# A change to a kernel

A Trainium2 kernel in raw Bass. Each change is traced through the code before it is run; then its result is given, and at the end why.

## The inputs

From the reference program:

~~~python
D_MODEL = 1024
BATCH = 1
SEQ = 256
DEPTH = 1
DEC_BATCH = 8
DEC_SEQ = 1
PAST_LEN = 1024
PAGE_SIZE = 128
HEAD_DIM = 64
A_HEADS = 8
A_WIDTH = A_HEADS * HEAD_DIM
A_DECAY_RANK = 64
A_ICLR_RANK = 64
A_GATE_RANK = 128
A_GN_EPS = 64e-5
B_HEADS = 8
B_KV_HEADS = 2
B_GROUP = B_HEADS // B_KV_HEADS
B_WIDTH = B_HEADS * HEAD_DIM
KV_WIDTH = B_KV_HEADS * HEAD_DIM
CMP_BLOCK = 32
CMP_HIDDEN = 128
SEL_BLOCK = 64
SEL_RATIO = SEL_BLOCK // CMP_BLOCK
TOP_N = 16
WINDOW = 512
Q_BLOCK = 128
FORCE_SCORE = 1e4
N_BUCKETS = 32
MAX_EXACT = N_BUCKETS // 2
MAX_DISTANCE = 1024
N_EXPERTS = 32
TOP_K = 4
D_FF = 1024
SWIGLU_ALPHA = 1.702
SWIGLU_LIMIT = 7.0
MOE_CHUNK = 128
NORM_EPS = 1e-6
NEG_INF = -1e30
A_COLS = (A_WIDTH, A_WIDTH, A_WIDTH, A_DECAY_RANK, A_ICLR_RANK, A_GATE_RANK)
A_PROJ = 3 * A_WIDTH + A_DECAY_RANK + A_ICLR_RANK + A_GATE_RANK
B_PROJ = B_WIDTH + 6 * KV_WIDTH + 3 * B_HEADS
GATE_PROJ = 2 * D_MODEL
MIX_COLS = (A_PROJ, B_PROJ, GATE_PROJ)
~~~

The reference program's inputs, by name, type and shape:

~~~text
x_prompt: float32 [1, 256, 1024]
x_sample: float32 [8, 1, 1024]
cache_cmp_kv: float32 [1, 80, 128, 2, 2, 64]
cache_sel_kv: float32 [1, 80, 128, 2, 2, 64]
state_win_kv: float32 [1, 8, 512, 2, 2, 64]
state_rwkv: float32 [1, 8, 8, 64, 64]
state_rwkv_shift: float32 [1, 8, 1792]
page_table: int32 [8, 8]
norm_attn: float32 [1, 1024]
w_in: float32 [1, 1024, 5144]
mu_shift: float32 [1, 1792]
w0: float32 [1, 512]
w_decay_up: float32 [1, 64, 512]
a0: float32 [1, 512]
w_iclr_up: float32 [1, 64, 512]
w_gate_up: float32 [1, 128, 512]
k_k: float32 [1, 512]
k_a: float32 [1, 512]
r_k: float32 [1, 8, 64]
ln_x_w: float32 [1, 512]
ln_x_b: float32 [1, 512]
pe_cmp_k: float32 [1, 32, 64]
pe_cmp_v: float32 [1, 32, 64]
w_cmp_k1: float32 [1, 2048, 128]
w_cmp_k2: float32 [1, 128, 64]
w_cmp_v1: float32 [1, 2048, 128]
w_cmp_v2: float32 [1, 128, 64]
rel_bias: float32 [32, 8]
w_br_a: float32 [1, 512, 1024]
w_br_b: float32 [1, 512, 1024]
w_out: float32 [1, 1024, 1024]
norm_ffn: float32 [1, 1024]
w_router: float32 [1, 1024, 32]
b_router: float32 [1, 32]
w_up: float32 [1, 32, 1024, 2048]
b_up: float32 [1, 32, 2048]
w_down: float32 [1, 32, 1024, 1024]
b_down: float32 [1, 32, 1024]
norm_final: float32 [1024]
~~~

## The kernel

This version passes the check below. Parts that the changes do not touch are left out, as marked.

~~~python
import math
from contextlib import ExitStack
import numpy as np
import concourse.bass as bass
from concourse import mybir
F32 = mybir.dt.float32
BF16 = mybir.dt.bfloat16
I32 = mybir.dt.int32
U32 = mybir.dt.uint32
ALU = mybir.AluOpType
ACT = mybir.ActivationFunctionType
AX = mybir.AxisListType.X
P = 128
D = 1024
KD = D // P
TP, TS = 256, 8
T = TP + TS
TILES = [(0, P), (P, P), (TP, TS)]
HD = 64
AP_COLS = 1792
NA_T = AP_COLS // P
QT, KVT, GT, MT = 14, 18, 24, 25
NT = 41
CH = 64
NORM_EPS, GN_EPS = 1e-6, 64e-5
NPAGE, PAGE, NB = 8, 128, 8
# ... lines 27 to 33 left out
SLOTS = 64
# ... lines 35 to 78 left out
def build(nc, a, o, scratch):
    ctx = ExitStack()
    with ctx:
        stage_sems = []
        def sem(name, lasting=False):
            s = nc.alloc_semaphore(name)
            if not lasting:
                stage_sems.append(s)
            return s
# ... lines 88 to 98 left out
        def stepper(eng, chain):
            def step(ins, signal=None):
# ... lines 101 to 103 left out
                eng.wait_ge(s.sem, s.n)
            return step
        act_chain, dve_chain, pool_chain = (Signal(n + "_step", lasting=True) for n in ("act", "dve", "pool"))
        psum = ctx.enter_context(nc.psum_tensor("bank", [P, 8, 512], F32))
        banks = [psum[:, i, :] for i in range(8)]
# ... lines 109 to 114 left out
        after = P
# ... lines 116 to 132 left out
        DEAD = -(-(BASE + 4 * (NT - MT + 12) * T + 4 * 4 * HD) // LINE) * LINE
# ... lines 134 to 160 left out
        gT, qT, yaT = sb(front, "gates_T", [P, NT - MT, T]), sb(front, "q_T", [P, 4, T]), sb(front, "yaT", [P, 4, T])
        C = {"gate": sb(front, "rw_gate", [P, 4, T]), "out_st": sb(front, "state_out", [P, 4, HD])}
        pT = sb(front, "pT", [P, MT - 4, T])
        kvtok = sb(front, "kvtok", [P, 3, 768])
# ... lines 165 to 168 left out
        outs = Signal("outputs_written", lasting=True)
# ... lines 170 to 175 left out
        def cmp_weights(sp, dst, late, done, paced=False):
            for i, name in enumerate("kv"):
                for g, gs in enumerate(halves_of):
                    if paced and i + g:
                        sp.wait_ge(done, 16 * (2 * i + g))
                    sp.dma_start(dst[gs, i], a[f"w_cmp_{name}1"][0][1024 * late:1024 * late + 1024, :].rearrange("(r d) n -> d r n", d=HD)).then_inc(done, 16)
        halves_of = (slice(0, HD), slice(HD, P))
        def state_rows(t, u):
            c0 = HD // 2 * HD * (u // 2)
            return t.rearrange("b h i j -> (b h) (i j)")[u % 2::2, c0:c0 + HD // 2 * HD]
        def filled(bank, n):
            for _ in range(n):
# ... lines 188 to 199 stand in the diff
            C["raw"] = [z.rearrange("p (t c) -> p t c", t=2) for z in (xf[:, 0:2048], late[:, 0:2048])]
            C["w_in"], C["idx_ok"] = sem("cmp_w_in", True), sem("block_rows_ready", True)
            C["raw_in"] = [sem(f"blocks_in{i}", True) for i in range(8)]
# ... lines 203 to 207 left out
            with ExitStack() as st:
                ps = sb(st, "shifted", [P, NA_T, T])
                ar = sb(st, "rw_at_rt", [P, 2, 4, T])
                q = {"gate": C["gate"], "k2": sb(st, "rw_k2", [P, 4, T])}
# ... lines 212 to 220 left out
        def project(ps, ar, q, wc, av, br, vt, ktt, r, k, v):
            with nc.Block() as block, ExitStack() as st:
                hT = C["hT"]
# ... lines 224 to 227 left out
                later = C["w1"][:].rearrange("p a b c -> p (a b c)")
# ... lines 229 to 231 left out
                omm, mp = sb(st, "one_minus_mu", [P, NA_T]), sb(st, "prev_times_mu", [P, NA_T, TS])
                smc = sb(st, "sample_columns", [P, 6, 4 * TS])
                sample_cols = lambda i: smc[:, i, :].rearrange("p (b m) -> p m b", m=4)
                flat = lambda z: z[:].rearrange("p a b c -> p (a b c)")
                shift_rows = flat(av)[0:TS, 0:AP_COLS]
# ... lines 237 to 247 left out
                w_in = [sem(f"w_in{i}") for i in range(3)]
# ... lines 249 to 254 left out
                kvp, kv_ok, shp, sh_ok = sem("kv_turned"), sem("kv_ready"), sem("shift_turned"), sem("shift_ready")
# ... lines 256 to 265 left out
                hA = kvtok[:].rearrange("p a b -> p (a b)")[:, 0:KD * T].rearrange("p (k t) -> p k t", k=KD)
                attn_gain, eps, all_ones = sb(st, "attn_gain", [P, KD]), sb(st, "norm_eps", [P, 1]), sb(st, "all_ones", [P, P])
                diag, scale = sb(st, "scale_diag", [P, T]), sb(st, "token_scale", [P, T])
# ... lines 269 to 271 left out
                def _(sp):
                    sp.dma_start(masks[:, 0:P], a["c_masks"][:, 0:P]).then_inc(id_in, 16)
                    sp.dma_start(x[0:TS, 2, :], a["x_sample"][:, 0, :]).then_inc(x_in[2], 16)
                    sp.dma_start(x[:, 0, :], a["x_prompt"][0, 0:P, :]).then_inc(x_in[0], 16)
                    sp.dma_start(x[:, 1, :], a["x_prompt"][0, P:TP, :]).then_inc(x_in[1], 16)
                    for g, ts in enumerate(groups):
# ... lines 278 to 287 left out
                            sp.wait_ge(proj, sum(len(ts2) for ts2 in groups[:g - 2]))
                        sp.dma_start(w[:, g % 3, :, 0:n],
                                     a["w_in"][0][:, c_of(ts[0]):c_of(ts[0]) + n].rearrange("(k p) n -> p k n", p=P)).then_inc(w_in[g % 3], 16)
                    for t in range(2):
# ... lines 292 to 306 stand in the diff
                    for name, n in (("norm_attn", 8), ("mu_shift", 14), ("w0", 4), ("a0", 4), ("k_k", 4), ("k_a", 4), ("r_k", 4)):
                        src = a[name][0].flatten() if len(a[name].shape) > 2 else a[name][0]
                        pool.dma_start(rows[PRM[name]:PRM[name] + n, :], src.rearrange("(r c) -> r c", c=P)).then_inc(prm_in, 16)
                    for kc in range(KD):
                        if kc == 0:
# ... lines 312 to 314 left out
                        nc.gpsimd.tensor_tensor(hT[:, kc, :], hA[:, kc, :], scale[:], ALU.mult).then_inc(hT_ok, 1)
# ... lines 316 to 322 left out
                    pool.wait_ge(w_in[last % 3], 16 * (last // 3 + 1))
                    pool.dma_start(o["win_s"][0, :, 0:511].rearrange("b (u v) a g d -> b u (v a g d)", u=7),
# ... lines 325 to 327 left out
                def _(act):
# ... lines 329 to 341 left out
                    def rooted(i, t):
                        n = TILES[t][1]
                        act.wait_ge(sq, i + 1)
                        nc.scalar.activation(ss[0:n, t:t + 1], ss[0:n, t:t + 1], ACT.Sqrt, bias=eps[0:n, 0:1], scale=1.0 / D).then_inc(root, 1)
                    act.wait_ge(ag_in, 16)
                    for kc in range(1, KD, 2):
                        act.wait_ge(hTp, kc + 1)
                        nc.scalar.activation(hA[:, kc, 0:TP], banks[turn_bank[kc % 4]][:, 0:TP], ACT.Copy, scale=attn_gain[:, kc:kc + 1]).then_inc(hA_a, 1)
# ... lines 350 to 356 left out
                    def evicted(lo, hi):
                        for i in range(lo, hi):
# ... lines 359 to 362 left out
                    def lora_out(i):
# ... lines 364 to 370 left out
                        else:
                            ins = nc.scalar.activation(q["gate"][:, m, :], src, ACT.Copy)
                        ins.then_inc(lev, 1)
                    act.wait_ge(ps_ok.sem, 2)
                    nc.scalar.activation(act_in[0:64, 0, :], ps[0:64, 12, :], ACT.Tanh).then_inc(lin, 1)
# ... lines 376 to 391 left out
                    nc.scalar.activation(ar[:, 1, :, 0:TP], cum[:, :, 0:TP], ACT.Exp, scale=-decay).then_inc(exps, 1)
                    nc.scalar.activation(q["bt"][:, :, 0:TP], cum[:, :, 0:TP], ACT.Exp, scale=decay).then_inc(exps, 1)
                    nc.scalar.activation(ar[:, 0, :, 0:TP], ar[:, 0, :, 0:TP], ACT.Exp, scale=-decay).then_inc(exps, 1)
                    nc.scalar.activation(sample_cols(0), sig[:, :, TP:T], ACT.Exp, scale=-decay).then_inc(exps, 1)
                    evicted(17, 25)
                    for i, dst in enumerate((vt, av[:, :, 0, :], br[:, :, 0, :], ktt)):
# ... lines 398 to 400 left out
                        nc.scalar.activation(dst[:, 8:16, :], banks[aux[(2 * i + 1) % 4]].rearrange("p (c f) -> p c f", f=HD), ACT.Copy).then_inc(tk_a, 1)
                @block.vector
                def _(dve):
# ... lines 404 to 411 left out
                    tt_(hA[:, :, TP:T], banks[7][:, NA_T * TS:(NA_T + KD) * TS].rearrange("p (k t) -> p k t", t=TS),
                        attn_gain[:].unsqueeze(2).to_broadcast([P, KD, TS]), ALU.mult).then_inc(hA_d, 1)
                    for kc in range(0, KD, 2):
                        dve.wait_ge(hTp, kc + 1)
                        nc.vector.tensor_scalar(hA[:, kc, 0:TP], banks[turn_bank[kc % 4]][:, 0:TP], attn_gain[:, kc:kc + 1], None, ALU.mult).then_inc(hA_d, 1)
# ... lines 417 to 422 left out
                    nc.vector.tensor_copy(scale[:], banks[1][:, 0:T]).then_inc(sc_ok, 1)
                    dve.wait_ge(sc_ok, 1)
                    def evicted_raw(lo, hi):
                        for i in range(lo, hi):
                            dve.wait_ge(proj, i + 1)
                            tt_(tile_of(tiles[i]), banks[2 + i % 4][:, 0:T], scale[:], ALU.mult).then_inc(evict, 1)
# ... lines 429 to 483 left out
                    for i in range(6):
                        dve.wait_ge(kvp, i + 1)
                        n = TILES[i // 2][1]
                        nc.vector.tensor_copy(kvtok[0:n, i // 2, 384 * (i % 2):384 * (i % 2) + 384], banks[aux[i % 4]][0:n, 0:384]).then_inc(kv_ok, 1)
# ... lines 488 to 492 left out
                    for i, dst in enumerate((vt, av[:, :, 0, :], br[:, :, 0, :], ktt)):
# ... lines 494 to 496 left out
                        nc.vector.tensor_copy(dst[:, 0:8, :], banks[aux[(2 * i) % 4]].rearrange("p (c f) -> p c f", f=HD)).then_inc(tk_d, 1)
                @block.tensor
                def _(pe):
# ... lines 500 to 507 left out
                    def raw_ready(kc):
                        pe.wait_ge(*((hA_a, kc // 2 + 1) if kc % 2 else (hA_d, kc // 2 + 2)))
# ... lines 510 to 528 left out
                    def projected(lo, hi):
                        for i in range(lo, hi):
# ... lines 531 to 533 left out
                            if j == groups[g][0]:
                                pe.wait_ge(w_in[g % 3], 16 * (g // 3 + 1))
# ... lines 536 to 539 left out
                            for kc in range(KD):
                                if i == 0:
                                    raw_ready(kc)
                                mm = mmul(banks[2 + i % 4][0:n, 0:T], w[:, g % 3, kc, c:c + n], (hA if i < RAW else hT)[:, kc, :], start=(kc == 0), stop=(kc == KD - 1))
# ... lines 544 to 575 left out
                    for i in range(6):
# ... lines 577 to 579 left out
                        else:
                            pe.wait_ge(kv_ok, i - 3)
# ... lines 582 to 584 left out
                    pe.wait_ge(kv_ok, 3)
                    pe.wait_ge(smc_ok, 5)
                    for i in range(6):
                        for u in range(4):
                            g, gs = u % 2, halves_of[u % 2]
                            c0, n = (HD * g, HD) if i < 5 else (HD * g + HD // 2 * (u // 2), HD // 2)
                            mm = mmul(banks[aux[2]][32 * u:32 * u + 32, HD * i:HD * i + n], smc[gs, i, :], ident[gs, c0:c0 + n],
# ... lines 592 to 594 left out
                    for i, src in enumerate((v, ar[:, 0], sig, ia)):
                        for tt in range(2):
# ... lines 597 to 600 left out
                            else:
                                pe.wait_ge(kv_ok, (5, 6, 0, 4)[2 * i + tt])
# ... lines 603 to 608 left out
        def rwkv_chunks(ar, q, bk, wc, av, br, vt, ktt, r, v):
            with nc.Block() as block, ExitStack() as st:
# ... lines 611 to 615 left out
                Dg = gT[:].rearrange("p a b -> p (a b)")[:, 0:16 * HD].rearrange("p (a b) -> p a b", b=HD)
# ... lines 617 to 624 left out
                dg_ok, mtd, mt_ok, rt_ok = Signal("decay_diag_ready"), sem("transition_done"), sem("transition_ready"), sem("rt_ready")
# ... lines 626 to 632 left out
                @block.sync
                def _(sp):
                    for u in range(4):
# ... lines 636 to 641 stand in the diff
                @block.scalar
                def _(act):
                    copy = lambda dst, src: nc.scalar.activation(dst, src, ACT.Copy)
# ... lines 645 to 680 left out
                def _(dve):
# ... lines 682 to 725 left out
                    for c in range(1, 4):
                        cs = slice(4 * c, 4 * c + 4)
                        both = banks[c - 1].rearrange("p (m c f) -> p m c f", m=4, c=2)
                        dve.wait_ge(mtd, c)
# ... lines 730 to 740 left out
                def _(pe):
# ... lines 742 to 812 left out
                    def added(lo, lh, rh, start, ok):
                        for tt in range(2):
                            for b, g, gs in both_parts:
                                mm = mmul(banks[lo + tt][gs, HD * b:HD * b + HD], lh[gs, 8 * tt + b, :], rh[gs, 8 * tt + b, :],
# ... lines 817 to 830 left out
                    for c in range(1, 4):
# ... lines 832 to 835 left out
                        mm.then_inc(mtd, 1)
                    added(6, br[:, :, 0, :], wu[:, :, 1, :], False, nd)
                    added(4, wu[:, :, 1, :], br[:, :, 1, :], False, None)
                    for c in range(1, 4):
# ... lines 840 to 844 left out
                        for m in range(4):
                            for gs in halves_of:
                                lo = HD * (4 * (c % 2) + m)
                                mm = mmul(banks[3][gs, lo:lo + HD], MTr[gs, 4 * c + m, :], NS[gs, 4 * c - 4 + m, :], start=True, stop=True)
# ... lines 849 to 851 left out
                        for m in range(4):
                            for gs in halves_of:
                                lo = HD * (4 * (c % 2) + m)
                                mm = mmul(banks[4 + c // 2][gs, lo:lo + HD], NS[gs, 4 * c - 4 + m, :], ar[gs, 1, m, CH * c:CH * c + CH],
# ... lines 856 to 862 left out
                    filled(banks[6], 2)
# ... lines 864 to 866 left out
        def attend():
            with ExitStack() as st:
                sel = sb(st, "sel_rows", [P, NB, 2, 4, 256])
                rows = sb(st, "sel_row_ids", [P, 16], U32)
                spare = pT[:, 0:10, :].rearrange("p a b -> p (a b)")
                sc_ = {"Q": spare[:, 0:TS * 32].rearrange("p (b h) -> p b h", b=TS), "bias": spare[:, 256:256 + PAST + 1],
# ... lines 873 to 881 left out
                compress(sel, rows, qg, hot, B0, B1, gtok, bin_)
                attend_prompt(sel, rows, qg, B0, B1, gtok, sc_, sel_in, bin_)
                br_in = [sem(f"branch_{n}_w_in") for n in "ab"]
                attend_samples(sel, qg, B1, sc_, sel_in, br_in)
                merge(sel, br_in)
        def compress(sel, rows, qg, hot, B0, B1, gtok, bin_):
            with nc.Block() as block, ExitStack() as st:
# ... lines 889 to 894 stand in the diff
                gl = spare[:, 0:4 * T].rearrange("p (a b c) -> p a b c", a=2, b=2)
                e = spare[:, NF:NF + 4 * T].rearrange("p (m t) -> p m t", m=4)
                sS, vec, val, sa, ysm, s_in, wkv_out = (C[z] for z in ("sS", "vec", "val", "sa", "ysm", "s_in", "wkv_out"))
# ... lines 898 to 904 left out
                w1 = [C["w1"], sb(st, "w_cmp1_late", [P, 2, 16, P])]
# ... lines 906 to 913 left out
                turned, fl_a, fl_d, hid = sem("pair_turned"), sem("pair_ready_act"), sem("pair_ready_dve"), sem("hidden_done")
                extra_ok, pe_ok, gl_ok, kc, vc = sem("prompt_pairs_ready"), sem("pe_bias_ready"), sem("hidden_ready"), sem("kc_done"), sem("vc_done")
# ... lines 916 to 922 left out
                def _(sp):
# ... lines 924 to 930 left out
                    cmp_weights(sp, w1[1], 1, w_late)
# ... lines 932 to 934 left out
                    b = scratch["bias"].tensor
                    sp.dma_start(B0, bass.AP(b, P, [[1, P], [NX, 8], [1, P]])).then_inc(bin_, 16)
                    sp.dma_start(B1[:], bass.AP(b, P, [[1, P], [NX, 8], [1, TP]])).then_inc(bin_, 16)
# ... lines 938 to 945 stand in the diff
                def _(pool):
                    for p in range(2, 8):
                        cmp_piece(pool, p)
# ... lines 949 to 951 left out
                    for m in range(4):
                        pool.wait_ge(aff, m + 1)
                        step(nc.gpsimd.tensor_tensor(y[:, m, :], y[:, m, :], bonus[:, m, :], ALU.add))
                        step(nc.gpsimd.tensor_tensor(yaT[:, m, :], y[:, m, :], C["gate"][:, m, :], ALU.mult))
                @block.scalar
                def _(act):
                    copy = lambda dst, src: nc.scalar.activation(dst, src, ACT.Copy)
                    for kv in range(2):
                        copy(extra[:, kv, :, 0:NCB], tile_of(KVT + kv)[:, 0:TP].rearrange("p (n r) -> p r n", n=NCB)).then_inc(extra_ok, 1)
                    for b in range(NR // 2):
                        r = 2 * b
                        act.wait_ge(turned, r + 1)
# ... lines 964 to 969 left out
                        for i in (i for i, at in enumerate(at_half) if at // 2 == b and i in on_act):
                            act.wait_ge(setd, i + 1)
                            if i < 7:
                                nc.scalar.activation(qg[:, i - 3, :], banks[3][:, 0:T], ACT.Copy, scale=SCALE).then_inc(set_a, 1)
                            elif i == 8:
                                copy(y[:, :, TP:T], banks[3][:, 0:4 * TS].rearrange("p (m t) -> p m t", m=4)).then_inc(set_a, 1)
# ... lines 976 to 984 left out
                            nc.scalar.activation(e[:, m, :], y[:, m, :], ACT.Square).then_inc(sqr, 1)
                    act.wait_ge(pe_ok, 2)
                    for kv in range(2):
# ... lines 988 to 993 stand in the diff
                    tt_ = nc.vector.tensor_tensor
                    w_, kk_, b_, k_, r_ = (vec[:, i, :] for i in range(5))
                    def sample_half(task):
# ... lines 997 to 1027 left out
                    for b in range(NR // 2):
                        r = 2 * b + 1
                        dve.wait_ge(turned, r + 1)
# ... lines 1031 to 1063 left out
                    dve.wait_ge(kc, 1)
# ... lines 1065 to 1069 left out
                def _(pe):
                    mmul = nc.tensor.matmul
                    pe.wait_ge(C["w_in"], 96)
                    def layer1(r):
# ... lines 1074 to 1076 left out
                        for kv in range(2):
                            for g, gs in enumerate(halves_of):
                                mmul(banks[4 + 2 * kv + g][:, 0:T + 1], w1[r // 16][gs, kv, r % 16, :], fl[gs, 2 * (r % 4) + kv, :],
                                     start=(r == 0), stop=(r == NR - 1)).then_inc(hid, 1)
                    def setup(i):
# ... lines 1082 to 1097 left out
                        elif i == 8:
                            pe.wait_ge(y_parts.sem, 2)
                            for u in range(4):
                                us, to = slice(32 * u, 32 * u + 32), 64 * (u % 2) + 32 * (u // 2)
                                mm = mmul(banks[3][to:to + 32, 0:4 * TS].rearrange("p (m b) -> p m b", m=4), ysm[us, :],
# ... lines 1103 to 1109 left out
                    for b in range(NR // 2):
                        if b % 2 == 0:
                            pe.wait_ge(C["raw_in"][b // 2], 32)
                        for r in (2 * b, 2 * b + 1):
                            if r >= 3:
                                pe.wait_ge((fl_a, fl_d)[(r - 3) % 2], 2 * ((r - 3) // 2) + 1)
                            for kv in range(2):
                                for t in range(2):
                                    c0 = 256 * (r % 4) + P * kv
                                    mm = nc.tensor.transpose(banks[r % 3][:, TP * kv + P * t:TP * kv + P * t + P], raw[b // 2][:, t, c0:c0 + P], ident)
                            mm.then_inc(turned, 1)
# ... lines 1121 to 1123 left out
                            layer1(2 * b - 2)
                            layer1(2 * b - 1)
                        if 2 * b + 1 in at_half:
# ... lines 1127 to 1133 stand in the diff
                    mm.then_inc(kc, 1)
                    pe.wait_ge(gl_ok, 4)
                    for t, (t0, n) in enumerate(TILES):
# ... lines 1137 to 1143 stand in the diff
                pc = sb(st, "cmp_p", [P, 2, 4, 2, NCB])
                cmx, cden = sb(st, "cmp_max", [P, 16]), sb(st, "cmp_den", [P, 16])
                pcT = x[0:NCB].rearrange("p a b -> p (a b)")[:, 0:2048].rearrange("p (u t) -> p u t", u=16)
                s_sb = sb(st, "scores", [P, 4, 2, TP])
                mx, den, cf = sb(st, "row_max", [P, 16, 2]), sb(st, "row_sum", [P, 16, 2]), sb(st, "coef", [P, 16, 2])
                pTs = sb(st, "probsT", [P, 4, 512])
                cin = sem("at_cols_in")
                cs, cx, cxe, cp, cpd, cpe = (sem("c_" + n) for n in ("scores", "sub", "exp", "p", "turned", "pT_ready"))
# ... lines 1152 to 1159 stand in the diff
                gate_bank = lambda t: banks[4 + t % 2] if t < AHEAD else banks[6 + t % 2]
# ... lines 1161 to 1167 stand in the diff
                    sp.dma_start(sc_["bias"], bass.AP(scratch["bias"].tensor, ZERO, [[0, 16], [NX, 8], [1, PAST + 1]])).then_inc(sc_["in"], 16)
                    sp.wait_ge(cin, 16)
                @block.gpsimd
                def _(pool):
# ... lines 1172 to 1181 left out
                    for s in range(NB):
                        pool.wait_ge(mtd, s + 1)
                        for c in range(2):
                            pool.indirect_dma_start(sel[:, s, c].rearrange("p r n -> p (r n)"), None, src,
                                                    bass.IndirectOffsetOnAxis(ap=rows[:, 2 * s + c:2 * s + c + 1], axis=0)).then_inc(sel_in[s], 16)
                @block.scalar
                def _(act):
                    def gate(t):
                        act.wait_ge(mtd, t + 1)
                        nc.scalar.activation(gT[:, t, :], gate_bank(t)[:, 0:T], ACT.Tanh, scale=0.5).then_inc(mte, 1)
# ... lines 1192 to 1197 left out
                    def turned(i):
                        nk = P * (units[i][1] + 1)
                        act.wait_ge(td, i + 1)
# ... lines 1201 to 1207 stand in the diff
                        gate(t)
                    exps(0)
                    exps(1)
                    for i in range(16):
# ... lines 1212 to 1214 left out
                        if i >= 1 and tile_beside[i - 1] != tile_beside[i]:
                            gate(tile_beside[i - 1])
                        turned(i)
                    gate(tile_beside[15])
# ... lines 1219 to 1281 left out
                    output(6)
                    output(7)
                @block.tensor
                def _(pe):
# ... lines 1286 to 1299 stand in the diff
                                c = 16 * r + 8 * tt
                                mm = mmul(banks[6 + g][:, c:c + 8], qg[gs, r, P * tt:P * tt + P], KcT[gs, TP:T], start=True, stop=True)
                    mm.then_inc(cs, 1)
                    for t in range(1, AHEAD - 1):
                        gate(t, 0, KD)
# ... lines 1305 to 1333 left out
                    def values(j):
# ... lines 1335 to 1341 left out
                        for br in range(2):
                            for kt in range(tt + 1):
                                c = P * ((tt + 1) * br + kt)
                                for odd, gs in enumerate(halves_of):
                                    mm = mmul(banks[4 + g][gs, 0:P], kvtok[:, kt, 384 + 256 * br + HD * g:384 + 256 * br + HD * g + HD],
# ... lines 1347 to 1349 left out
                    gate(AHEAD - 1, 0, KD)
                    pe.wait_ge(cpe, 4)
                    pe.wait_ge(mte, AHEAD)
                    for i in range(16):
                        if i % 2 == 0 and i < 14:
                            scores(i + 2)
                        lo, n = (0, KD) if i < 8 else (KD // 2 * (i % 2), KD // 2)
                        gate(tile_beside[i], lo, lo + n // 2)
                        turn(i)
                        gate(tile_beside[i], lo + n // 2, lo + n)
# ... lines 1360 to 1363 left out
        def attend_samples(sel, qg, B1, sc_, sel_in, br_in):
            with nc.Block() as block, ExitStack() as st:
# ... lines 1366 to 1368 left out
                win2, win_x = (z.rearrange("p a b -> p (a b)")[:, 0:2048].rearrange("p (s c n) -> p s c n", s=2, c=4) for z in (C["hT"][:], x[:]))
                win = [win4[:, s] for s in range(NB - 4)] + [win2[:, s] for s in range(2)] + [win_x[:, s] for s in range(2)]
                spare = pT[:, 0:10, :].rearrange("p a b -> p (a b)")
                parts = spare[:, 1281:1281 + 16 * HD].rearrange("p (a d) -> p a d", d=HD)
                flat = C["w1"][:].rearrange("p a b c -> p (a b c)")
# ... lines 1374 to 1377 left out
                group, jg, hmask, one_b = const[:, 0:P], const[:, P:P + 4], const[:, P + 4:P + 12], const[0:TS, P + 46:2 * P + 46]
# ... lines 1379 to 1383 left out
                gate, gates8 = sb(st, "s_gate", [P, 3]), sb(st, "s_gates8", [P, 3, 8])
# ... lines 1385 to 1387 left out
                w_in = [sem(f"win_in{j}") for j in range(2)]
                own_d, own_ok = sem("own_rows_done"), sem("own_rows_ready")
                misc, turned, ev_a, ev_d, acc = (sem("s_" + n) for n in ("misc_scores", "k_turned", "kT_act", "kT_dve", "scores_added"))
# ... lines 1391 to 1400 left out
                n_d = lambda u: u + 1 - n_a(u)
                @block.sync
                def _(sp):
# ... lines 1404 to 1411 stand in the diff
                        sp.wait_ge(w_in[j], 16 * 4)
                @block.scalar
                def _(act):
                    copy = lambda dst, src: nc.scalar.activation(dst, src, ACT.Copy)
                    for u in by_act:
                        act.wait_ge(turned, u + 1)
# ... lines 1418 to 1434 left out
                def _(dve):
# ... lines 1436 to 1444 left out
                    step(nc.vector.reduce_sum(gate[:], gates8[:], axis=AX))
                    for u in range(0, 20, 2):
                        dve.wait_ge(turned, u + 1)
# ... lines 1448 to 1490 left out
                    step(tt_(cf[:], cf[:], gate[:], ALU.mult))
# ... lines 1492 to 1506 left out
                def _(pe):
                    mmul = nc.tensor.matmul
                    pe.wait_ge(c_in, 32)
                    mmul(banks[0][:, 0:2 * P].rearrange("p (i c) -> p i c", i=2), one_b, kvtok[0:TS, 2, 256:768].rearrange("p (i a c) -> p i a c", i=2, a=2)[:, :, 1, :],
                         start=True, stop=True)
                    mmul(banks[0][:, 2 * P:2 * P + 24], one_b, sc_["gtok"][0:TS, 2, :], start=True, stop=True).then_inc(own_d, 1)
# ... lines 1513 to 1523 left out
                    def turn(gi):
                        j, c = groups[gi]
                        for k in range(4):
# ... lines 1527 to 1529 left out
                            else:
                                pe.wait_ge(w_in[j], 16 * 4)
# ... lines 1532 to 1540 left out
                            mm.then_inc(turned, 1)
# ... lines 1542 to 1593 left out
        def merge(sel, br_in):
            with nc.Block() as block, ExitStack() as st:
# ... lines 1596 to 1610 left out
                def _(sp):
# ... lines 1612 to 1617 left out
                    for dst, src in ((gain[:], bass.AP(a["norm_final"].tensor, 0, [[0, P], [1, D]])),
# ... lines 1619 to 1622 left out
                        sp.dma_start(dst, src).then_inc(R["in"], 16)
                    sp.wait_ge(outs.sem, 16 * 9)
# ... lines 1625 to 1635 left out
                def _(act):
                    nc.scalar.activation(root_w[:], ident[:, 0:1], ACT.Sqrt)
                    for m in range(KD):
                        act.wait_ge(od, m + 1)
                        nc.scalar.activation(xT[:, m, :], banks[m % 2][:, 0:T], ACT.Copy, scale=0.5).then_inc(oe, 1)
# ... lines 1641 to 1725 left out
        def route(st):
# ... lines 1727 to 1758 left out
            def act_routes(act):
# ... lines 1760 to 1765 left out
                def rows_out(i):
# ... lines 1767 to 1771 left out
                    nc.scalar.activation(h[t][0:n, cols], row_banks[i][0:n, :], ACT.Copy, scale=ss[0:n, t:t + 1]).then_inc(h_ok, 1)
# ... lines 1773 to 1786 left out
            def dve_routes(dve):
# ... lines 1788 to 1796 left out
                ts_(ss[0:TS, 2:3], means(2, 3, TS), NORM_EPS, None, ALU.add).then_inc(ms, 1)
# ... lines 1798 to 1893 left out
            def pool_routes(pool):
                pool.wait_ge(S["rows_stored"], 48)
                pool.wait_ge(first_d, 1)
                nc.gpsimd.tensor_copy(B["kept_samples"], h[2][0:TS, :]).then_inc(S["kept"], 1)
# ... lines 1898 to 1965 left out
        def expert_tiles(B, S, st, sp_routes, pool_routes, act_routes, dve_routes, pe_routes, gains, dve_routes_more, pool_routes_more, pe_routes_more):
# ... lines 1967 to 1982 left out
            def summed(eng, again, i):
                if again:
                    eng.wait_ge(added, 6 * MORE)
                else:
                    eng.wait_ge(S["added"], 6 * (NEXP - 1) + 2 * i + 2)
# ... lines 1988 to 1998 left out
            with nc.Block() as block:
                @block.sync
                def _(sp):
# ... lines 2002 to 2032 left out
                    def further(c, e, first):
                        if not first:
                            sp.wait_ge(down_done, c)
                        for k in range(8):
                            sp.dma_start(slot_of(k), a["w_up"][0][bass.ds(e, 1), P * k:P * k + P, :].rearrange("e p n -> (e p) n")).then_inc(w_in, 16)
                            sp.dma_start(slot_of(8 + k // 2)[:, D * (k % 2):D * (k % 2) + D],
                                         a["w_down"][0][bass.ds(e, 1), P * k:P * k + P, :].rearrange("e p n -> (e p) n")).then_inc(w_in, 16)
# ... lines 2040 to 2044 left out
                    for t in norm_order:
                        t0, n = TILES[t]
                        sp.wait_ge(y_ok[t], 1)
                        dst = o["y_p"][0, t0:t0 + n, :] if t < 2 else o["y_s"][:, 0, :]
                        sp.dma_start(dst, y_out[t][0:n]).then_inc(outs.sem, 16)
                        outs.n += 16
                    sp.wait_ge(win_copied, 16)
                    sp.wait_ge(outs.sem, outs.n)
                @block.gpsimd
                def _(pool):
# ... lines 2055 to 2081 left out
                    def sample_gained(again):
                        summed(pool, again, 0)
                        nc.gpsimd.tensor_tensor(gained, x[0:TS, 2, :], gain[0:TS, :], ALU.mult).then_inc(z_ok, 1)
# ... lines 2085 to 2090 left out
                def _(act):
                    act_routes(act)
                    def turned_h(e):
                        act.wait_ge(S["h_turned"], e + 1)
                        nc.scalar.activation(B["hT"][:].rearrange("p a b -> p (a b)"), banks[7][:], ACT.Copy).then_inc(S["hT_ready"], 1)
                    def sigmoid(e):
                        act.wait_ge(S["g_ready"], e + 1)
                        nc.scalar.activation(B["sig"][:], B["g"][:], ACT.Sigmoid, scale=1.702).then_inc(S["sig_ready"], 1)
# ... lines 2099 to 2127 left out
                    def further(c, e, first):
                        act.wait_ge(g_ready, c + 1)
                        nc.scalar.activation(B["sig"][:], B["g"][:], ACT.Sigmoid, scale=1.702).then_inc(sig_ready, 1)
                        act.wait_ge(h_turned, c + 1)
                        copy(B["hT"][:].rearrange("p a b -> p (a b)"), banks[7]).then_inc(hT_ready, 1)
                        act.wait_ge(down_done, c + 1)
                        copy(y[:], banks[4]).then_inc(y_ready, 1)
                    def norm(again):
                        for i, t in enumerate(norm_order):
# ... lines 2137 to 2140 left out
                            nc.scalar.activation(ss[0:n, again, t:t + 1], ss[0:n, again, t:t + 1], ACT.Sqrt, bias=eps[0:n, 0:1], scale=1.0 / D).then_inc(root, 1)
                        act.wait_ge(z_ok, again + 1)
                        act.wait_ge(s_ok, again + 1)
                        nc.scalar.activation(y_out[2][0:TS], gained, ACT.Copy, scale=ss[0:TS, again, 2:3]).then_inc(y_ok[2], 1)
# ... lines 2145 to 2150 left out
                def _(dve):
# ... lines 2152 to 2160 left out
                    def adds(e, wait, to):
                        if wait:
                            dve.wait_ge(S["added"], 6 * e)
                        for i, (t, bank) in enumerate(to):
                            n = TILES[t][1]
                            dve.wait_ge(S["comb"], 3 * e + i // 2 + 1)
                            dst = x[0:n, t, 512 * (i % 2):512 * (i % 2) + 512]
                            nc.vector.tensor_tensor(dst, banks[bank][0:n, :], dst, ALU.add).then_inc(S["added"], 1)
# ... lines 2169 to 2209 left out
                        nc.vector.tensor_tensor(B["own"][:], R["num"][:, 1:SLOTS + 1].unsqueeze(1).to_broadcast([P, 3, SLOTS]),
                                                B["place"][:, :, bass.ds(e, 1)].to_broadcast([P, 3, SLOTS]), ALU.is_equal).then_inc(S["own_ready"], 1)
# ... lines 2212 to 2233 left out
                    def norm(again):
                        for i, t in enumerate(norm_order):
                            n, scale = TILES[t][1], ss[0:TILES[t][1], again, t:t + 1]
                            dve.wait_ge(root, 3 * again + i + 1)
                            if t == 2:
                                nc.vector.reciprocal(scale, scale).then_inc(s_ok, 1)
                            else:
                                step(nc.vector.reciprocal(scale, scale))
                                nc.vector.scalar_tensor_tensor(y_out[t][0:n], x[0:n, t, :], scale, gain[0:n, :], ALU.mult, ALU.mult).then_inc(y_ok[t], 1)
# ... lines 2243 to 2246 left out
                    def further(c, e, first):
# ... lines 2248 to 2269 left out
                        for i, (t, bank) in enumerate(sums):
                            n = TILES[t][1]
                            dst = x[0:n, t, 512 * (i % 2):512 * (i % 2) + 512]
                            nc.vector.tensor_tensor(dst, banks[bank][0:n, :], dst, ALU.add).then_inc(added, 1)
# ... lines 2274 to 2276 left out
                def _(pe):
# ... lines 2278 to 2310 left out
                    def upper_bias(e):
                        pe.wait_ge(S["pick_up"], e + 1)
                        for n in (0, 2, 1, 3):
                            lo, es = SLOTS * (n % 2), slice(NEXP * (n // 2), NEXP * (n // 2) + NEXP)
# ... lines 2315 to 2333 left out
                    def up(e, wait, back, late=False, first_pair=None, e_ninth=False, tables=None):
# ... lines 2335 to 2339 left out
                        for k in range(KD):
# ... lines 2341 to 2354 left out
                            for n in range(4):
                                lo = SLOTS * (n % 2)
# ... lines 2357 to 2430 left out
                    def further(c, e, first):
# ... lines 2432 to 2439 left out
                        pe.wait_ge(w_in, 256 * (c + 1))
                        for n in range(4):
                            lo = SLOTS * (n % 2)
# ... lines 2443 to 2453 left out
                        for n in range(2):
                            lo = SLOTS * n
# ... lines 2456 to 2501 left out
~~~

## The check

Each version is built for the chip and then run in the instruction-level simulator with its race detector on. The run must end, and the outputs must be finite and agree with the reference within bounds. A version can fail by a data race, a semaphore race, a deadlock, NaN or inf, wrong values, a read of memory that it has not written, or a refusal by the build. The simulator fills memory that was never written with NaN and refuses most reads of bytes that still belong to an earlier tile. The race detector takes semaphore waits and drains, with what follows from them, as order. Queue order serves between TensorE's matmuls and transposes, except in the row-tile case below; on another engine it does not order a compute instruction's write after an earlier compute instruction's read, whatever the distance. It also counts as data races, when nothing orders them, two engines on one PSUM bank and 32-partition quadrant, reads included; two matmuls from different row tiles of one tiling mode into one bank and quadrant; and two Pool instructions in which different Q7 cores both read or both write the same 16 partitions, the cores being counted from each operand's start partition. A wait on an engine's compute instruction covers its earlier compute instructions. Most reads of SBUF or PSUM bytes last written under another tensor's name are refused, padding included.

## Change 1, to the kernel above

~~~diff
--- before.py
+++ after.py
@@ -188,12 +188,18 @@
                 nc.tensor.matmul(bank[:, 0:2 * P], ident, masks[:, 0:2 * P], start=True, stop=True)
         def gate_weights(sp, g):
             c0 = 3096 + 256 * g
-            sp.dma_start(C["gate_w"][:, g % 2], a["w_in"][0][:, c0:c0 + 256].rearrange("(k p) n -> p k n", p=P)).then_inc(C["gate_in"][g % 2], 16)
+            sp.dma_start(C["gate_w"][g], a["w_in"][0][:, c0:c0 + 256].rearrange("(k p) n -> p k n", p=P)).then_inc(C["gate_in"][g if g < 2 else 2 + g % 2], 16)
+        def gate_weights_here(eng, g):
+            eng.wait_ge(C["gate_in"][g if g < 2 else 2 + g % 2], 16 * max(1, g // 2))
+        def gate_products(t, lo, hi, bank):
+            for kc in range(lo, hi):
+                mm = nc.tensor.matmul(bank[:, 0:T], C["gate_w"][t // 2][:, kc, P * (t % 2):P * (t % 2) + P], C["hT"][:, kc, :], start=(kc == 0), stop=(kc == KD - 1))
+            return mm
         def rwkv():
             C["w1"], C["w2"] = sb(front, "w_cmp1", [P, 2, 16, P]), sb(front, "w_cmp2", [P, 2, HD])
             C["idx"] = sb(front, "block_rows", [P, 8, 2], U32)
-            C["gate_w"] = C["w1"][:].rearrange("p a b c -> p (a b c)").rearrange("p (r k n) -> p r k n", r=2, k=KD)
-            C["gate_in"] = [sem(f"gate_w_in{i}", True) for i in range(2)]
+            C["gate_in"] = [sem(f"gate_w_in{i}", True) for i in range(4)]
+            C["gate_done"], C["gate_ready"] = sem("merge_gate_done", True), sem("merge_gate_ready", True)
             C["hT"] = sb(front, "hT", [P, KD, T])
             xf = x[:].rearrange("p a b -> p (a b)")
             late = gT[:].rearrange("p a b -> p (a b)")
@@ -292,15 +298,6 @@
                         sp.dma_start(pages[:, t:t + 1],
                                      bass.AP(a["page_table"].tensor, 32 * t, [[1, 32], [0, 4], [1, 1]])).then_inc(pg_in, 16)
                     sp.dma_start(cols8[:], a["c_cols"][:, 4:12]).then_inc(pg_in, 16)
-                    sp.wait_ge(kv_ok, 6)
-                    for b, name in enumerate(("cmp", "sel", "win")):
-                        for t in range(2):
-                            sp.dma_start(o[name + "_p"][0, 0, P * t:P * t + P].rearrange("t a g d -> t (a g d)"),
-                                         kvtok[:, t, 256 * b:256 * b + 256]).then_inc(outs.sem, 16)
-                        dst = o["win_s"][0, :, 511] if name == "win" else o[name + "_s"][0, :, 0]
-                        sp.dma_start(dst.rearrange("t a g d -> t (a g d)"),
-                                     kvtok[0:TS, 2, 256 * b:256 * b + 256]).then_inc(outs.sem, 16)
-                    outs.n += 16 * 9
                 @block.gpsimd
                 def _(pool):
                     pool.dma_start(shift_rows, a["state_rwkv_shift"][0]).then_inc(sh_in, 16)
@@ -636,6 +633,14 @@
                         sp.dma_start(sS[32 * u:32 * u + 32].rearrange("p i j -> p (i j)"), state_rows(a["state_rwkv"][0], u)).then_inc(s_in, 16)
                     sp.wait_ge(s_in, 16 * 4)
                     cmp_weights(sp, C["w1"], 0, C["w_in"], paced=True)
+                    for b, name in enumerate(("cmp", "sel", "win")):
+                        for t in range(2):
+                            sp.dma_start(o[name + "_p"][0, 0, P * t:P * t + P].rearrange("t a g d -> t (a g d)"),
+                                         kvtok[:, t, 256 * b:256 * b + 256]).then_inc(outs.sem, 16)
+                        dst = o["win_s"][0, :, 511] if name == "win" else o[name + "_s"][0, :, 0]
+                        sp.dma_start(dst.rearrange("t a g d -> t (a g d)"),
+                                     kvtok[0:TS, 2, 256 * b:256 * b + 256]).then_inc(outs.sem, 16)
+                    outs.n += 16 * 9
                     sp.wait_ge(C["w_in"], 64)
                     for i, n_ in enumerate("kv"):
                         sp.dma_start(C["w2"][:, i], a[f"w_cmp_{n_}2"][0]).then_inc(C["w_in"], 16)
@@ -889,6 +894,8 @@
                 room = sel[:].rearrange("p a b c d -> p (a b c d)")
                 C["raw"] += [room[:, 2048 * i:2048 * i + 2048].rearrange("p (t c) -> p t c", t=2) for i in range(6)]
                 raw, w2 = C["raw"], C["w2"]
+                ring2 = C["w1"][:].rearrange("p a b c -> p (a b c)").rearrange("p (r k n) -> p r k n", r=2, k=KD)
+                C["gate_w"] = [room[:, 2048:4096].rearrange("p (k n) -> p k n", k=KD)] + [ring2[:, g % 2] for g in range(1, (NT - MT) // 2)]
                 spare = room[:, 6 * 2048:8 * 2048]
                 NF = 8 * (T + 1)
                 fl = spare[:, 0:NF].rearrange("p (b c) -> p b c", b=8)
@@ -938,8 +945,10 @@
                     sp.wait_ge(s_parts.sem, 2)
                     for u in range(4):
                         sp.dma_start(state_rows(o["wkv_s"][0], u), sS[32 * u:32 * u + 32].rearrange("p i j -> p (i j)")).then_inc(wkv_out, 16)
+                    sp.wait_ge(turned, 16)
+                    gate_weights(sp, 0)
                     sp.wait_ge(hid, 64)
-                    for g in range(2):
+                    for g in (1, 2):
                         gate_weights(sp, g)
                     sp.wait_ge(wkv_out, 16 * 6)
                 @block.gpsimd
@@ -988,6 +997,8 @@
                         for g in range(2):
                             nc.scalar.activation(gl[:, kv, g, :], banks[4 + 2 * kv + g][:, 0:T], ACT.Gelu_apprx_tanh,
                                                  bias=peb[:, kv:kv + 1]).then_inc(gl_ok, 1)
+                    act.wait_ge(C["gate_done"], 1)
+                    nc.scalar.activation(gT[:, 0, :], banks[2][:, 0:T], ACT.Tanh, scale=0.5).then_inc(C["gate_ready"], 1)
                 @block.vector
                 def _(dve):
                     step = stepper(dve, dve_chain)
@@ -1127,7 +1138,8 @@
                             setup(at_half.index(2 * b + 1))
                     layer1(NR - 2)
                     layer1(NR - 1)
-                    filled(banks[2], 4)
+                    gate_weights_here(pe, 0)
+                    gate_products(0, 0, KD, banks[2]).then_inc(C["gate_done"], 1)
                     pe.wait_ge(gl_ok, 2)
                     for g in range(2):
                         mm = mmul(banks[0][HD * g:HD * g + HD, 0:T], w2[:, 0, :], gl[:, 0, g, :], start=True, stop=True)
@@ -1137,7 +1149,6 @@
                         for g in range(2):
                             mm = mmul(banks[1][0:n, P * t + HD * g:P * t + HD * g + HD], gl[:, 1, g, t0:t0 + n], w2[:, 1, :], start=True, stop=True)
                     mm.then_inc(vc, 1)
-                    filled(banks[2], 2)
         def attend_prompt(sel, rows, qg, B0, B1, gtok, sc_, sel_in, bin_):
             with nc.Block() as block, ExitStack() as st:
                 cseen = sb(st, "cmp_seen", [P, 2, 2, NCB])
@@ -1152,8 +1163,7 @@
                 sd, se_, ex, td, te, od, oe = (sem("p_" + n) for n in ("scores", "ready", "exps", "turned", "pT_ready", "out", "out_ready"))
                 weighted = sem("p_weighted")
                 units = [(2 * rp + r + 4 * g, tt) for rp in range(2) for tt in range(2) for r in range(2) for g in range(2)]
-                w, w_in = C["gate_w"], C["gate_in"]
-                mtd, mte = sem("merge_gate_done"), sem("merge_gate_ready")
+                mtd, mte = C["gate_done"], C["gate_ready"]
                 pc_ok = Signal("cmp_p_cleared")
                 NG, AHEAD = NT - MT, 4
                 tile_beside = [AHEAD + i if i < 8 else AHEAD + 8 + (i - 8) // 2 for i in range(16)]
@@ -1161,7 +1171,7 @@
                 @block.sync
                 def _(sp):
                     sp.dma_start(cseen[:], a["c_cmp_seen"]).then_inc(cin, 16)
-                    for g in range(2, NG // 2):
+                    for g in range(3, NG // 2):
                         sp.wait_ge(mtd, 2 * (g - 1))
                         gate_weights(sp, g)
                     sp.dma_start(sc_["const"][:], a["c_samples"]).then_inc(sc_["in"], 16)
@@ -1201,7 +1211,6 @@
                         if i >= 4:
                             act.wait_ge(od, (i - 4) // 4 * 2 + i % 2 + 1)
                         nc.scalar.activation(pTs[:, i % 4, 0:2 * nk], banks[2 + i % 2][:, 0:2 * nk], ACT.Copy).then_inc(te, 1)
-                    gate(0)
                     act.wait_ge(cx, 1)
                     nc.scalar.activation(pc[:].rearrange("p a b c d -> p (a b c d)"), pc[:].rearrange("p a b c d -> p (a b c d)"), ACT.Exp).then_inc(cxe, 1)
                     for t in range(1, AHEAD):
@@ -1286,14 +1295,12 @@
                     mmul = nc.tensor.matmul
                     def gate(t, lo, hi):
                         if lo == 0:
-                            pe.wait_ge(w_in[t // 2 % 2], 16 * (t // 4 + 1))
+                            gate_weights_here(pe, t // 2)
                             if t >= 2 and t != AHEAD and t != AHEAD + 1:
                                 pe.wait_ge(mte, t - 1)
-                        for kc in range(lo, hi):
-                            mm = mmul(gate_bank(t)[:, 0:T], w[:, t // 2 % 2, kc, P * (t % 2):P * (t % 2) + P], C["hT"][:, kc, :], start=(kc == 0), stop=(kc == KD - 1))
+                        mm = gate_products(t, lo, hi, gate_bank(t))
                         if hi == KD:
                             mm.then_inc(mtd, 1)
-                    gate(0, 0, KD)
                     for r in range(4):
                         for tt in range(2):
                             for g, gs in enumerate(halves_of):
@@ -1404,8 +1411,8 @@
                     for s in range(NB):
                         sp.dma_start(win[s].rearrange("p c n -> p (c n)"),
                                      a["state_win_kv"][0, s].rearrange("(p c) a g d -> p (c a g d)", p=P)).then_inc(w_in[s // 4], 16)
-                    sp.wait_ge(turned, 16)
                     for i, n in enumerate("ab"):
+                        sp.wait_ge(turned, 8 * i + 8)
                         for c in range(4):
                             sp.dma_start(sel[:, 4 * i + c, :, :, 0:P], a[f"w_br_{n}"][0][P * c:P * c + P, :].rearrange("p (a b n) -> p a b n", a=2, b=4)).then_inc(br_in[i], 16)
                     for j in range(2):
~~~

### Trace

1. The hunks in order:
- `gate_weights` writes list entry `C["gate_w"][g]` on four semaphores. New: `gate_weights_here`, `gate_products`, lasting `gate_done` and `gate_ready`.
- Nine kvtok output DMAs leave `project`, with the sp wait `kv_ok >= 6`, and enter `rwkv_chunks`.
- `compress` defines `C["gate_w"]`: entry 0 in `room[:, 2048:4096]`, entries 1 to 7 in C["w1"].
- sp in `compress` loads g=0 after `turned >= 16`, and g=1,2 after `hid >= 64`.
- ACT writes `gT[:, 0, :]` from bank 2. PE puts tile 0 in bank 2, and both `filled` calls go.
- `attend_prompt` takes over the semaphores, loads from g=3, and loses `gate(0)` on ACT and PE.
- `attend_samples` splits `turned >= 16` into 8 and 16.

2. Slots and sizes. NT-MT = 16, so `range(1, (NT - MT) // 2)` gives g=1..7 and the list has eight entries. The w1 tile has 2\*16\*128 = 4096 floats per partition; ring2 is 2\*8\*256 = 4096. g=1,3,5,7 use ring slot 1 and g=2,4,6 slot 0. Entry 0 is 2048 floats inside `sel`. No new tile is allocated.

3. Semaphore values. The index `g if g < 2 else 2 + g % 2` gives g=0→0, 1→1, 2→2, 3→3, 4→2, 5→3, 6→2, 7→3. The waits `16 * max(1, g // 2)` are 16,16,16,16,32,32,48,48. Semaphore 2 reaches 16, 32, 48 with g=2,4,6, and semaphore 3 with g=3,5,7. Can a later DMA's engine increments satisfy an earlier wait, the hazard the Trainium skill's DMA page describes for a shared semaphore? g=4 is issued after `mtd >= 6`. Tile 4 precedes that and had already waited for g=2's 16. g=5 needs `mtd >= 8`, after tiles 6 and 7 used g=3. No wait is met early.

4. Entry 0 overlays `raw[3]`: raw is [xf, late] plus six room slices, so `room[:, 2048:4096]` is index 3. Who reads it last? Transposes take `raw[b // 2]`, so b=6,7 and r=12..15. `mm.then_inc(turned, 1)` comes once per r, so 16 means r=0..15 have finished. The gather into it precedes those transposes through `pe.wait_ge(C["raw_in"][b // 2], 32)`. The new DMA is ordered after both, and all names are views of `sel`.

5. Ring slots. `hid` rises four times per r, so 64 covers r=0..15, the range in which `w1[r // 16]` is C["w1"]. g=1 and g=2 therefore overwrite finished weights. In `attend_prompt`, g=3 waits `mtd >= 4` and replaces g=1 (tiles 2,3). g=4 waits 6 and replaces g=2 (tiles 4,5). g=7 waits 12 and replaces g=5 (tiles 10,11). Each wait covers exactly the last reader.

6. Tile 1 also reads entry 0, now within `attend_prompt`. Which gather overwrites it? `sel[:, s, c]` has stride 2048 per s, so entry 0 is `sel[:, 1]`. Pool waits `mtd >= s + 1`, which is 2 for s=1. `mtd` is 1 after tile 0 in `compress` and 2 after tile 1, first in `range(1, AHEAD - 1)`. s=0 may start at once: its bytes are raw[2], read at b=4,5 in the earlier block. Its row ids are prepared in left-out lines whose order does not visibly rest on mtd.

7. Bank 2. Transposes use `banks[r % 3]`; r=29 is the last in bank 2. The removed `filled(banks[2], 4)` wrote that bank at the same point, after `layer1(NR - 1)`, which consumes r=31, evicted by DVE after r=29. The eight extra columns stay in the same bank. ACT reads it after `gate_done >= 1`, signalled by the final product. Could a later PE write meet that read? kc uses bank 0, vc bank 1, and the trailing `filled(banks[2], 2)` is gone. Width 264 fits 512. start is set at kc=0, which the Trainium skill's PSUM page says clears the written bits before overwriting.

8. `gT[:, 0, :]` covers floats 0..263 of gT, which is also raw[1]. Its transposes are r=4..7, long before gate_done. Might another compress value, such as y or bonus, lie there? Those locations are left out. Values carried from `rwkv_chunks` cannot share 0:2048 with raw[1], because pieces 0 and 1 are not among pool's `range(2, 8)` and so are loaded before. Nothing printed uses these bytes afterwards.

9. Cycle check. PE waits for g=0 before the kc matmuls. sp reaches g=0 after `s_parts >= 2` and `turned >= 16`. Would s_parts need kc? Setup 8 in the PE loop already waits `y_parts >= 2`, and the output parts come from the sample recurrence, whose tasks sit in DVE's loop ahead of `dve.wait_ge(kc, 1)`. ACT issues all four gelus before waiting for gate_done, so `gl_ok` is not held. No cycle appears.

10. Prompt counts. ACT's gates begin at t=1 and wait `mtd >= 2`; `mte` starts at 1. PE tile 2 uses bank 4 and waits `mte >= 1`. Tile 0 used bank 2, so bank 4 has no pending reader. Tile 3 waits 2 for tile 1's bank 5. `mte >= AHEAD` is reached by tiles 0..3. hT must be intact in `compress`; tile 0 read the same bytes one block later before, so compress does not change them.

11. Moved outputs. DVE writes kvtok in `project`, and the DMAs now start in the following block, whose boundary stands in for the removed kv_ok wait. hA, the other user of kvtok, belongs to project. Later blocks still read kvtok's V columns, and no printed line of them writes kvtok. Nine increments still give 144, which `merge` waits for, and `outs.n` adds the same 144. The C["w_in"] pacing is separate.

12. `attend_samples`. i=0 overwrites the K halves of `sel[:, 0:4]` at `turned >= 8`, i=1 those of `sel[:, 4:8]` at 16. Do the first eight units belong to samples 0..3? `turn` takes `j, c = groups[gi]` and four k. `w_in[j]` maps j to the sample half, so one sel group is four samples with one c. Eight units cover samples 0..3 if groups start (0,0),(0,1); if they started (0,0),(1,0), this would race. The list is left out. The printed lines do not show a race, and the split matches an order with j outermost. V halves at 128:256 are untouched.

13. The riskiest new access is the early write into `sel` K halves, which rests on the unseen groups order. Next is entry 0 in `sel[:, 1]`, closed by `pool.wait_ge(mtd, s + 1)`. Counts, slots and banks agree everywhere visible. The forecast is a pass, with a data race as the residual risk.

Verdict before the run: it passes the check (chance of passing: 82 in 100).

### Result

The version passed the check. It also gave the right result on a Trainium2 chip.

## Why change 1 passed

A near version failed with a semaphore race:

~~~text
SemaphoreRace: The program ends on core 0 but no engine of the core is ordered after these semaphore increments. Wait for each on core 0 before the program ends (a plain Pool drain also waits for Pool's own DMAs):
  semaphore $113 outputs_written: SP (I-5191) (incremented it to 160), SP (I-5193) (incremented it to 176), SP (I-5195) (incremented it to 192)
~~~

From that version to this one:

~~~diff
--- before.py
+++ after.py
@@ -641,4 +641,5 @@
                         sp.dma_start(dst.rearrange("t a g d -> t (a g d)"),
                                      kvtok[0:TS, 2, 256 * b:256 * b + 256]).then_inc(outs.sem, 16)
+                    outs.n += 16 * 9
                     sp.wait_ge(C["w_in"], 64)
                     for i, n_ in enumerate("kv"):
~~~

The place that could break most easily, judged by the near run, is the host-side count that moves with the nine kvtok output DMAs. `then_inc(outs.sem, 16)` raises the semaphore on the device, but `outs.n` is only a Python number, and it sets the last wait, `sp.wait_ge(outs.sem, outs.n)`.

The nine DMAs (three names, three each) give 144. `merge` waits for these with the constant `16 * 9`. The three `y_out` DMAs then raise the semaphore to 160, 176 and 192, and each adds 16 to `outs.n`. With `outs.n += 16 * 9` carried into `rwkv_chunks`, the last wait asks for 144 + 48 = 192, so SP is ordered after all three.

The near version differs only in lacking that line. On the printed lines its last wait asks for 48, which the first nine DMAs already satisfy. The message names exactly the increments to 160, 176 and 192 as unordered at the program's end. The nine are not named, as the constant wait in `merge` covers them.

The deciding rule, that some engine must be ordered after each such increment before the program ends, comes from the message. That a DMA's data has landed only at its full increment comes from the Trainium skill's DMA page.

The trace in hindsight. The forecast was right. Step 11 decided the count: 3 × 3 × 16 = 144, and "`outs.n` adds the same 144". It stopped at the wait in `merge`, though. It did not follow `outs.n` to the last wait at 144 + 48 = 192, which is where the near version fails.

Step 13 ranked the early write into the `sel` K halves as riskiest. Steps 6, 8, 9 and 12 rested partly on left-out lines: the row ids, the places of y and bonus, the sample tasks and the groups order. The pass shows that the simulator met no race, deadlock or wrong value there, and the chip run gave the right result. It does not print those lines.

To carry over. When DMAs that signal a shared semaphore move to another block, follow the build-time counter that moves with them to every wait computed from it, the last one of the program included, and compare that wait with the sum of all increments.
